# A change to a kernel

A Trainium2 kernel in raw Bass. Each change is traced through the code before it is run; then its result is given, and at the end why.

## The inputs

From the reference program:

~~~python
D_MODEL = 1024
BATCH = 1
SEQ = 256
DEPTH = 1
N_MIXERS = 2
ATT_HEADS = 8
ATT_HEAD_DIM = D_MODEL // ATT_HEADS
MOBA_BLOCK = 256
MOBA_TOPK = 3
MOBA_QUERY_CHUNK = 32
MLSTM_HEADS = 8
MLSTM_DV = D_MODEL // MLSTM_HEADS
MLSTM_DQK = MLSTM_DV // 2
MLSTM_CHUNK = 64
GATE_SOFTCAP = 15.0
D_FF = 4 * D_MODEL
RMS_EPS = 1e-6
N_ATTN_LAYERS = (DEPTH + N_MIXERS - 1) // N_MIXERS
N_MLSTM_LAYERS = DEPTH // N_MIXERS
DEPTH_2 = 2
CHUNK = 64
Q_BLOCK = 128
HEAD_DIM = 64
CONV_WIDTH = D_MODEL // 2
LRU_WIDTH = D_MODEL // 2
CONV_GROUPS = CONV_WIDTH // HEAD_DIM
LRU_HEADS = LRU_WIDTH // HEAD_DIM
SHORT_CONV_K = 3
LRU_CONV_K = 4
RG_C = 8.0
SB_HEADS = D_MODEL // HEAD_DIM
D_FF_2 = ((8 * D_MODEL // 3 + 255) // 256) * 256
N_MOD = 6
EPS = 1e-6
_drawn_inputs = setup_inputs
def setup_inputs(seed=0):
    out = dict(first_inputs(seed))
    for name, value in second_inputs(seed + 1).items():
        if name != "x":
            out[name + "_2"] = value
    return out
def setup_inputs(seed=0):
    import zlib
    import numpy as np
    out = dict(_drawn_inputs(seed))
    spreads = {}
    factors = {'l0_ada_b_2': 2.716,
     'l0_mix_norm_2': 8.0,
     'l0_conv_b_b_2': 64.0,
     'l0_rg_a_w_2': 3.487,
     'l0_rg_a_b_2': 64.0,
     'l0_rg_x_b_2': 64.0,
     'l0_ffn_norm_2': 64.0,
     'l1_ada_b_2': 4.141,
     'l1_mix_norm_2': 64.0,
     'l1_q_norm_2': 64.0,
     'l1_k_norm_2': 64.0,
     'l1_ffn_norm_2': 64.0,
     'l1_w_qkv_2': 2.669,
     'l1_w_out_2': 2.672}
    for name, (base, spread) in spreads.items():
        noise = np.random.default_rng([zlib.crc32(name.encode()), seed]).standard_normal(out[name].shape)
        drawn = base * np.exp(spread * noise) if base else spread * noise
        out[name] = __import__('jax').numpy.asarray(drawn.astype(out[name].dtype))
    for name, factor in factors.items():
        out[name] = (out[name] * factor).astype(out[name].dtype)
    return out
~~~

## The kernel

This version passes the check below. Parts that the changes do not touch are left out, as marked.

~~~python
from contextlib import ExitStack
import concourse.bass as bass
from concourse import mybir
F32 = mybir.dt.float32
F32R = mybir.dt.float32r
ALU = mybir.AluOpType
ACT = mybir.ActivationFunctionType
AX = mybir.AxisListType
P = 128
TOK = 256
NT = TOK // P
D = 1024
KB = D // P
CH = 512
HALF = 256
UNIT = 2048
PART = UNIT // 2
SLOTS = 4
# ... lines 19 to 29 left out
F_SG = 2816
NJ_MLP = F_MLP // CH
NJ_SG = F_SG // 256
SC = P + TOK
U_QKV1 = 0
U_WO1 = U_QKV1 + 12
U_MLP = U_WO1 + 4
U_WIN = U_MLP + 4 * NJ_MLP
U_WOUT0 = U_WIN + 10
U_SG0 = U_WOUT0 + 4
U_QKV2 = U_SG0 + 3 * NJ_SG
U_WOUT1 = U_QKV2 + 12
U_SG1 = U_WOUT1 + 4
# ... lines 43 to 62 left out
OUT_LO_FIRST = ((0, 0), (1, 0), (0, 1), (1, 1))
OUT_HI_FIRST = ((0, 1), (1, 1), (0, 0), (1, 0))
def plus(base, i, per):
    return base if i is None else i * per + base
def block_program(nc, a, out):
    ctx = ExitStack()
    with ctx:
# ... lines 70 to 73 left out
        def sem(name):
            return ctx.enter_context(nc.semaphore(name))
        w_raw = sb("w_raw", [P, SLOTS, PART])
        w_hi = sb("w_hi", [P, SLOTS, PART], F32R)
        w_lo = sb("w_lo", [P, SLOTS, PART], F32R)
# ... lines 79 to 82 left out
        xn = sb("xn", [P, NT, D])
        aT = sb("aT", [P, 2, KB, TOK], F32R)
        aT_hi, aT_lo = aT[:, 0, :, :], aT[:, 1, :, :]
        hT_hi = sb("hT_hi", [P, 4, TOK], F32R)
        hT_lo = sb("hT_lo", [P, 4, TOK], F32R)
# ... lines 88 to 118 left out
        SH_M, G_M, GATE_M, SH_F, G_F, GATE_F = (mod[:, c * D:(c + 1) * D] for c in range(6))
# ... lines 120 to 148 left out
        acc = ps("acc", [P, 4, CH])
# ... lines 150 to 156 left out
        last_h = aT_hi[:, 0:4, :], aT_lo[:, 0:4, :]
# ... lines 158 to 160 left out
        def pair_out(p):
            bank = acc[:, p // 2, :] if p < 4 else ub[:, p // 2 - 2, :]
            return bank[:, (p % 2) * TOK:(p % 2 + 1) * TOK]
        def out_pairs(n):
            b = slice(2 * n, 2 * n + 2)
            if n < 2:
# ... lines 167 to 177 stand in the diff
        def blocks_in(banks):
            return banks.rearrange("p a (b n) -> p a b n", n=TOK)
# ... lines 180 to 195 left out
        w_loaded = [sem(f"w_loaded{n}") for n in range(SLOTS)]
        hi_done = sem("hi_done")
# ... lines 198 to 204 stand in the diff
        ada_bias = sem("ada_bias")
        ada_used = sem("ada_used")
        ada_sum = sem("ada_sum")
        ada_out = sem("ada_out")
# ... lines 209 to 220 left out
        sq_half = sem("sq_half")
# ... lines 222 to 229 left out
        x_ready = sem("x_ready")
# ... lines 231 to 288 left out
        y_hi = sem("y_hi")
        y_lo = sem("y_lo")
# ... lines 291 to 304 left out
        SG_U = (U_SG0, U_SG1)
        S0 = {0: 0, 1: NJ_SG - 1}
        def parts_to(u, i=None, per=0):
            return plus(2 * u, i, 2 * per)
# ... lines 309 to 327 left out
            def down(u, w, row_block, i=None, per=0):
                for q in range(2):
                    load_part(2 * u + q, D, w[:, bass.ds(row_block + q, 1), :], i, per)
# ... lines 331 to 462 left out
        def _(pool):
# ... lines 464 to 502 left out
            for lo, n, q0 in ((0, P, 0), (P, TOK, P)):
                part = neg_dist[:, lo:lo + n]
# ... lines 505 to 531 left out
        def _(act):
# ... lines 533 to 537 left out
            def split_hi(u, i=None, per=0):
                if u >= U_END:
                    return
                for v in range(2 * u, 2 * u + 2):
# ... lines 542 to 550 stand in the diff
            n_sq = [0]
# ... lines 552 to 554 left out
            def half_rstd(t, h, first):
                n_sq[0] += 1
                act.wait_ge(sq_done, n_sq[0])
                act.wait_ge(var_done, first)
# ... lines 559 to 561 left out
            def half_square(t, h, src, done):
                act.activation(squares[:, t, h * CH:(h + 1) * CH], src, ACT.Square, scale=D ** -0.5,
                               accum_out=half_sums[:, 2 * t + h:2 * t + h + 1]).then_inc(done, 1)
            n_norm = [0]
            def norm(u, layer=None, parts=(0, 0, 0, 0)):
# ... lines 567 to 569 left out
                for t in range(NT):
                    act.wait_ge(x_ready, 2 * (k - 1) + t + 1)
# ... lines 572 to 629 left out
            for step, n in ATT_STEPS:
                if step == "H":
                    split_hi(U_QKV1 + n)
                elif step == "X":
# ... lines 634 to 636 left out
                    act.activation(silu_c[:, :], ub[:, 0, 64:64 + KB], ACT.Silu).then_inc(cols_done, 1)
# ... lines 638 to 655 left out
                elif step == "W":
                    act.wait_ge(pT_ready, n + 1)
                    act.activation(probT[:, n, :], tp[:, n % 2, 0:SC], ACT.Copy).then_inc(pT_copied, 1)
                elif step == "V":
                    act.wait_ge(o_ready, n + 1)
# ... lines 661 to 673 stand in the diff
                half_square(0, 1, x[:, 0, CH:D], sq_done)
                half_rstd(0, 1, 3)
                act.wait_ge(post_scaled, 2)
# ... lines 677 to 682 stand in the diff
                act.wait_ge(x_ready, 2)
                half_square(1, 1, x[:, 1, CH:D], sq_done)
# ... lines 685 to 688 left out
            def mlp_first(u):
                ada_parts(0, 2, 4)
                split_hi(u + 2)
                act.wait_ge(w_used, parts_to(u + 2))
# ... lines 693 to 695 left out
                act.activation(hT_hi[:, :, :].rearrange("p (a b) n -> p a b n", a=2), blocks_in(acc[:, 0:2, :]),
                               ACT.Copy).then_inc(hT_hi_done, 1)
            def mlp_slice(u, j, i=None):
                split_hi(u + 2, i, 8)
                split_hi(u + 3, i, 8)
                act.wait_ge(w_used, parts_to(u + 2, i, 8))
# ... lines 702 to 712 left out
                act.wait_ge(w_used, parts_to(u + 4, i, 8))
                act.wait_ge(act_h, plus(j + 1, i, 2))
                act.activation(hT_hi[:, :, :], gbuf, ACT.Square).then_inc(hT_hi_done, 1)
# ... lines 716 to 723 left out
            def win_norm(u):
                n_norm[0] += 1
                act.wait_ge(half_done, 1)
                half_square(0, 0, acc[:, 0, :], sq_half)
                act.wait_ge(tile0_done, 2)
# ... lines 729 to 731 left out
                half_square(0, 0, x[:, 0, 0:CH], sq_half)
# ... lines 733 to 745 stand in the diff
                act.wait_ge(x_ready, 4)
                half_square(1, 1, x[:, 1, CH:D], sq_done)
# ... lines 748 to 752 left out
            for step, n in LRU_STEPS:
# ... lines 754 to 778 left out
                elif step == "E":
                    act.wait_ge(w_used, parts_to(U_WIN + 2 * n + 2))
                    b = 4 * WIN_CHUNKS[n]
                    banks = ub[:, :, :] if n == 4 else acc[:, 2 * (n % 2):2 * (n % 2) + 2, :]
# ... lines 783 to 863 left out
            for step, n in STICK_STEPS:
# ... lines 865 to 893 left out
                elif step == "C":
                    act.wait_ge(wT_ready, n + 1)
                    act.activation(stick_wT[:, 2 * n:2 * n + 2, :], tp[:, :, 0:SC], ACT.Copy).then_inc(wT_copied, 1)
                elif step == "O":
                    act.wait_ge(so_ready, 2 * n + 2)
                    bank, hi, _ = out_pairs(n)
                    act.activation(hi, bank, ACT.Copy).then_inc(so_hi, 1)
# ... lines 901 to 903 left out
        def _(dve):
# ... lines 905 to 909 left out
            def split_lo(u, i=None, per=0):
                if u >= U_END:
                    return
                for v in range(2 * u, 2 * u + 2):
# ... lines 914 to 921 stand in the diff
                    split_lo(u)
            def bank_lo(dst, hi, bank):
                return dve.tensor_tensor(dst, bank, hi.bitcast(F32), ALU.subtract)
# ... lines 925 to 935 stand in the diff
            def norm_lo(t, q):
# ... lines 937 to 939 left out
                part = (slice(None), slice(4 * q, 4 * q + 4), slice(t * P, (t + 1) * P))
                bank_lo(aT_lo[part], aT_hi[part], norm_banks(k, t)[q].rearrange("p (b n) -> p b n", n=P)).then_inc(n_lo, 1)
# ... lines 942 to 951 left out
            def mlp_norm(u, g_post, g):
                dve.wait_ge(sq_half, 1)
# ... lines 954 to 1013 left out
            def gate(t, g, n=None):
                part = columns(n)
                chained(dve.tensor_tensor(xn[:, t, part], acc_tile(t)[:, part], g[:, part], ALU.mult))
            def add_gated(t, n=None):
                part = columns(n)
                return dve.tensor_tensor(x[:, t, part], x[:, t, part], xn[:, t, part], ALU.add)
            def gated(t, g, n=None):
                gate(t, g, n)
                return add_gated(t, n)
            def gated_out(n, u_end, g_mod):
                dve.wait_ge(half_done, n)
                gated(0, g_mod, 0).then_inc(x_ready, 1)
                dve.wait_ge(tile0_done, n + 1)
                gated(0, g_mod, 1).then_inc(x_ready, 1)
                dve.wait_ge(half_done, n + 1)
                gated(1, g_mod, 0).then_inc(x_ready, 1)
# ... lines 1030 to 1042 stand in the diff
                norm_lo(0, 0)
# ... lines 1044 to 1047 left out
                norm_lo(1, 1)
# ... lines 1049 to 1067 stand in the diff
                norm_lo(0, 1)
                norm_rows(1, g, shift)
                split_part(2 * u_end + 2)
                norm_lo(1, 0)
                split_part(2 * u_end + 3)
                norm_lo(1, 1)
            def ada(slot, loads, third, col, before, i=None, per=0, step=0, src=None, dst=None):
# ... lines 1075 to 1077 left out
                part = mod[:, third * UNIT:(third + 1) * UNIT] if dst is None else dst
                dve.scalar_tensor_tensor(part, ada_slot[slot] if src is None else src, silu_c[:, bass.ds(col, 1)], part,
                                         ALU.mult, ALU.add).then_inc(ada_used, 1)
            def ada_mix(n):
# ... lines 1082 to 1087 left out
                part = mod[:, n % 2 * D:(n % 2 + 1) * D]
# ... lines 1089 to 1095 left out
            def ada_gain(layer, c, out):
# ... lines 1097 to 1099 left out
                part = mod[:, c * D:(c + 1) * D]
# ... lines 1101 to 1410 left out
            for step, n in STICK_STEPS:
# ... lines 1412 to 1428 left out
                elif step == "O":
                    dve.wait_ge(so_hi, n + 1)
# ... lines 1431 to 1437 stand in the diff
        @block.tensor
        def _(pe):
# ... lines 1440 to 1453 stand in the diff
                        part_ready(2 * u + q, i, per)
                        for t in range(NT):
                            for k in range(2 * q, 2 * q + 2):
                                c = slice((k % 2) * CH, (k % 2 + 1) * CH)
                                for w in (w_hi, w_lo):
                                    pe.matmul(bank(t), op_hi[:, k, t * P:(t + 1) * P], w[:, (2 * u + q) % SLOTS, c],
                                              start=h == first and k == 0 and w is w_hi, stop=False)
                    pe.wait_ge(y_lo, lo_count)
                    for q in range(2):
                        for t in range(NT):
                            for k in range(2 * q, 2 * q + 2):
                                c = slice((k % 2) * CH, (k % 2 + 1) * CH)
                                last = pe.matmul(bank(t), op_lo[:, k, t * P:(t + 1) * P], w_hi[:, (2 * u + q) % SLOTS, c],
# ... lines 1467 to 1484 stand in the diff
                        last = project_tile(2 * u + q, t, 2 * q, bank(t), op_hi, op_lo, h == first and q == 0,
# ... lines 1486 to 1499 stand in the diff
                    def hi(t, n, k):
# ... lines 1501 to 1507 stand in the diff
                        pe.wait_ge(hT_lo_done, lo_count)
                    lo(0, 0, 0)
                    lo(0, 0, 1).then_inc(half_done, 1)
                    for k in range(2):
# ... lines 1512 to 1517 stand in the diff
                            last = lo(1, n, k)
                            if n == 1:
                                last.then_inc(w_used, 1)
                        if n == 0:
                            last.then_inc(half_done, 1)
                    return
                for k in range(2):
                    v = 2 * u + k
                    part_ready(v, i, per)
                    if lo_count and k == 0:
                        for t in range(NT):
                            for n in range(2):
                                down_block(v, 2 * h, t, n, first, False, lo=False)
                        pe.wait_ge(hT_lo_done, lo_count)
                        for t in range(NT):
                            for n in range(2):
# ... lines 1534 to 1543 stand in the diff
                    pe.wait_ge(xn_done, 4 * k + 2 * t + g + 1)
# ... lines 1545 to 1550 left out
            def project_T(u, h, banks, i=None, per=0):
                for q in range(2):
                    v = 2 * u + q
                    part_ready(v, i, per)
                    for f in range(2):
                        outp = banks[f][:, h * TOK:(h + 1) * TOK]
                        for k in range(4):
                            c, b = slice(k * HALF + f * P, k * HALF + (f + 1) * P), 4 * q + k
                            wh, wl = w_hi[:, v % SLOTS, c], w_lo[:, v % SLOTS, c]
                            pe.matmul(outp, wh, aT_hi[:, b, :], start=b == 0, stop=False)
                            pe.matmul(outp, wh, aT_lo[:, b, :], start=False, stop=False)
                            last = pe.matmul(outp, wl, aT_hi[:, b, :], start=False, stop=b == KB - 1)
                    last.then_inc(w_used, 1)
            def project_T_wide(u, banks, i=None, per=0):
                for q in range(2):
                    v = 2 * u + q
                    part_ready(v, i, per)
                    for f in range(2):
                        for k in range(4):
                            c, b = slice(k * HALF + f * P, k * HALF + (f + 1) * P), 4 * q + k
                            pe.matmul(banks[f], w_hi[:, v % SLOTS, c], aT[:, :, b, :], start=b == 0, stop=False)
# ... lines 1572 to 1628 stand in the diff
                    for t in range(NT):
                        q = (b % 2) * TOK + t * P
                        last = pe.transpose(out[:, b // 2, q:q + P], h[:, t, b * P:(b + 1) * P], ident[:, :])
# ... lines 1632 to 1639 stand in the diff
                    pe.wait_ge(cT_v, before)
# ... lines 1641 to 1649 left out
            for n in range(2):
# ... lines 1651 to 1657 stand in the diff
            def weights_T(h, w):
# ... lines 1659 to 1666 left out
            for step, n in ATT_STEPS:
                if step == "U" and 1 < n < 12:
# ... lines 1669 to 1672 left out
                    if 1 <= c < 4:
                        project_T(U_QKV1 + n, n % 2, [acc[:, 2 * (c % 2) + p, :] for p in range(2)])
                    else:
# ... lines 1676 to 1682 stand in the diff
                        pe.transpose(ub[:, 0, 16 * b:16 * b + N_ROWS], rows[:, b * P:(b + 1) * P], ident[0:N_ROWS, 0:N_ROWS])
                    pe.transpose(ub[:, 0, 64:64 + KB], c_rows[:, :], ident[0:KB, 0:KB]).then_inc(cols_T, 1)
# ... lines 1685 to 1714 left out
            tp_banks = tp[:, 0, :], tp[:, 1, :]
# ... lines 1716 to 1718 left out
            def rounded_sums(m, halves, n):
                pe.wait_ge(ada_lo, n)
                for i in range(2):
                    hi, lo = (part[i] for part in halves)
                    out = sum_bank(m + i) if len(hi.shape) == 2 else blocks_of_bank(sum_bank(m + i), hi.shape[-1])
                    pe.matmul(out, ones_r[:, :], hi, start=True, stop=False)
                    pe.matmul(out, ones_r[:, :], lo, start=False, stop=True).then_inc(ada_sum, 1)
            def blocks_of_bank(bank, n):
                return bank.rearrange("p (b n) -> p b n", n=n)
            def hT_halves():
                return [[part[:, i * CH:(i + 1) * CH] for i in range(2)] for part in hT_sums]
# ... lines 1730 to 1744 stand in the diff
                if j == 1:
# ... lines 1746 to 1758 left out
                    mlp_slice(2 + q, i)
# ... lines 1760 to 1771 stand in the diff
                    if n == 2:
                        pe.wait_ge(ada_out, 8)
# ... lines 1774 to 1780 left out
                    project_T(U_WIN + n, n % 2, ub_banks if c == 4 else [acc[:, 2 * (c % 2) + p, :] for p in range(2)])
# ... lines 1782 to 1792 stand in the diff
                    rounded_sums(8 + 2 * n, hT_halves(), n + 1)
# ... lines 1794 to 1797 left out
                elif step == "G":
# ... lines 1799 to 1802 left out
                    for b in range(LB):
                        last = pe.matmul(ub[:, b // 2, (b % 2) * TOK:(b % 2 + 1) * TOK], rg_w[:, n, b, :],
# ... lines 1805 to 1814 stand in the diff
                    if j > 1:
# ... lines 1816 to 1819 left out
                    else:
                        pe.wait_ge(h_ready, j0 + 1)
# ... lines 1822 to 1839 stand in the diff
                        f = slice(SB_DH * e, SB_DH * (e + 1))
# ... lines 1841 to 1849 left out
                return last
# ... lines 1851 to 1856 stand in the diff
                    project(U_QKV2 + n // 2, n // 2 % 2, lambda t: acc[:, 2 * (c % 2) + t, :], parts=(n % 2,))
                elif step == "P":
                    if n == 24:
                        pe.wait_ge(v_a, 4)
# ... lines 1861 to 1868 stand in the diff
                elif step == "S":
# ... lines 1870 to 1883 left out
                elif step == "V":
                    pe.wait_ge(v_a, 3 if n < 4 else 4)
                    pe.wait_ge(v_v, 3 if n < 4 else 4)
                    pe.wait_ge(wT_copied, n + 1)
# ... lines 1888 to 1894 stand in the diff
    "c_2", "l0_ada_w_2", "l0_ada_b_2", "l0_mix_norm_2", "l0_w_in_2", "l0_conv_a_w_2", "l0_conv_b_w_2",
# ... lines 1896 to 1913 left out
~~~

## The check

Each version is built for the chip and then run in the instruction-level simulator with its race detector on. The run must end, and the outputs must be finite and agree with the reference within bounds. A version can fail by a data race, a semaphore race, a deadlock, NaN or inf, wrong values, a read of memory that it has not written, or a refusal by the build. The simulator fills memory that was never written with NaN and refuses most reads of bytes that still belong to an earlier tile.

## Change 1, to the kernel above

~~~diff
--- before.py
+++ after.py
@@ -167,11 +167,25 @@
                 return acc[:, n, :].rearrange("p (b n) -> p b n", n=TOK), hT_hi[:, b, :], hT_lo[:, b, :]
             return ub[:, n - 2, :].rearrange("p (b n) -> p b n", n=TOK), aT_hi[:, b, :], aT_lo[:, b, :]
         def sum_bank(m):
+            if m in (18, 19):
+                return acc[:, 2 + m % 2, :]
             if m < 8:
                 return (tp[:, 1, :] if m < 4 else acc[:, 1, :], ub[:, 0, :], ub[:, 1, :], acc[:, 2, :])[m % 4]
             return (tp if m < 12 else ub)[:, m % 2, :]
         def flat(h):
             return h.rearrange("p b n -> p (b n)")
+        apart = {2 * u + 1: (flat(hT_hi[:, :, :]), flat(hT_lo[:, :, :])) if u == U_WO1 + 2 else
+                 (flat(aT_hi[:, 4:KB, :]), flat(aT_lo[:, 4:KB, :]))
+                 for u in (U_WO1 + 2, U_WIN - 2, U_WOUT0 + 2, U_QKV2 - 1, U_WOUT1 + 2)}
+        before_in_slot = {v + SLOTS: v - SLOTS for v in apart}
+        swapped = {2 * U_QKV2 + 1: 1, 2 * U_QKV2 + 3: -1}
+        before_in_slot.update({2 * U_QKV2 + 1: 2 * U_QKV2 - 5, 2 * U_QKV2 + 3: 2 * U_QKV2 - 3})
+        def slot_of(v):
+            return (v + 2 * swapped.get(v, 0)) % SLOTS
+        def rounded_part(v):
+            return apart[v][0] if v in apart else w_hi[:, slot_of(v), :]
+        def rest_part(v):
+            return apart[v][1] if v in apart else w_lo[:, slot_of(v), :]
         hT_sums = flat(hT_hi[:, :, :]), flat(hT_lo[:, :, :])
         def ada_of(j, t):
             return 3 * (j % 2) + t
@@ -198,7 +212,9 @@
         lo_done = sem("lo_done")
         w_used = sem("w_used")
         half_done = sem("half_done")
+        tile0_first = sem("tile0_first")
         tile0_done = sem("tile0_done")
+        tile1_gated = sem("tile1_gated")
         mix_loaded = [sem(f"mix_loaded{n}") for n in range(6)]
         mix_used = sem("mix_used")
         ada_loaded = [sem(f"ada_loaded{n}") for n in range(6)]
@@ -542,9 +558,11 @@
                     split_part(v, i, per)
             def split_part(v, i=None, per=0):
                 act.wait_ge(w_loaded[v % SLOTS], plus(16 * (v // SLOTS + 1), i, 16 * 2 * per // SLOTS))
-                if v >= SLOTS:
+                if v in before_in_slot:
+                    act.wait_ge(w_used, before_in_slot[v] + 1)
+                elif v >= SLOTS:
                     act.wait_ge(w_used, plus(v - SLOTS + 1, i, 2 * per))
-                act.activation(w_hi[:, v % SLOTS, :], w_raw[:, v % SLOTS, :], ACT.Copy).then_inc(hi_done, 1)
+                act.activation(rounded_part(v), w_raw[:, v % SLOTS, :], ACT.Copy).then_inc(hi_done, 1)
             def splits(u0, u1):
                 for u in range(u0, u1):
                     split_hi(u)
@@ -661,13 +679,13 @@
                     act.activation(aT_hi[:, n, :], o_bank[n][:, 0:TOK], ACT.Copy).then_inc(o_hi, 1)
             def mlp_norm(u):
                 n_norm[0] += 1
-                act.wait_ge(w_used, parts_to(u - 1))
+                act.wait_ge(tile0_first, 1)
                 half_square(0, 0, acc[:, 0, :], sq_half)
-                half_square(1, 0, acc[:, 2, :], sq_half)
                 act.wait_ge(tile0_done, 1)
                 half_square(0, 1, acc[:, 1, :], sq_done)
                 half_rstd(0, 1, 1)
-                split_part(2 * u + 2)
+                act.wait_ge(w_used, parts_to(u - 1))
+                half_square(1, 0, acc[:, 2, :], sq_half)
                 act.wait_ge(x_half, 1)
                 half_square(0, 0, x[:, 0, 0:CH], sq_half)
                 act.wait_ge(x_ready, 1)
@@ -677,6 +695,7 @@
                 half_square(1, 1, acc[:, 3, :], sq_done)
                 half_rstd(1, 1, 2)
                 norm_hi(1, 0)
+                split_part(2 * u + 2)
                 split_part(2 * u + 3)
                 act.wait_ge(x_half, 2)
                 half_square(1, 0, x[:, 1, 0:CH], sq_half)
@@ -733,13 +752,13 @@
                 act.wait_ge(x_ready, 3)
                 half_square(0, 1, x[:, 0, CH:D], sq_done)
                 half_rstd(0, 1, 6)
-                split_part(2 * u + 2)
                 act.wait_ge(w_used, parts_to(u))
                 half_square(1, 1, acc[:, 3, :], sq_half)
                 act.wait_ge(post_scaled, 4)
                 half_square(1, 0, acc[:, 2, :], sq_done)
                 half_rstd(1, 0, 7)
                 norm_hi(2, 0)
+                split_part(2 * u + 2)
                 split_part(2 * u + 3)
                 act.wait_ge(x_half, 4)
                 half_square(1, 0, x[:, 1, 0:CH], sq_half)
@@ -914,8 +933,7 @@
                     split_part(v, i, per)
             def split_part(v, i=None, per=0):
                 dve.wait_ge(hi_done, hi_count(v, i, per))
-                n = v % SLOTS
-                dve.tensor_tensor(w_lo[:, n, :], w_raw[:, n, :], w_hi[:, n, :].bitcast(F32),
+                dve.tensor_tensor(rest_part(v), w_raw[:, v % SLOTS, :], rounded_part(v).bitcast(F32),
                                   ALU.subtract).then_inc(lo_done, 1)
             def splits(u0, u1):
                 for u in range(u0, u1):
@@ -925,11 +943,13 @@
             n_norm, n_rstd = [0], [0]
             def norm_scale(t, g):
                 chained(dve.tensor_tensor(xn[:, t, :], x[:, t, :], g, ALU.mult))
-            def norm_rows(t, g, shift):
+            def norm_rows(t, g, shift, out=0):
                 n_rstd[0] += 1
                 dve.wait_ge(rstd_done, n_rstd[0])
                 src, op, by = (x[:, t, :], ALU.mult, g) if shift is None else (xn[:, t, :], ALU.add, shift)
                 for g in range(2):
+                    if out:
+                        dve.wait_ge(ada_out, out + g + 1)
                     c = slice(g * CH, (g + 1) * CH)
                     dve.scalar_tensor_tensor(xn[:, t, c], src[:, c], rstd[:, t:t + 1], by[:, c], ALU.mult,
                                              op).then_inc(xn_done, 1)
@@ -1030,13 +1050,18 @@
                 dve.wait_ge(w_used, parts_to(u_end))
                 gated(1, g_mod, 1).then_inc(x_ready, 1)
             def gated_norm(n, u_end, g_mod, g, shift):
+                dve.wait_ge(half_done, n)
+                gated(0, g_mod, 0)
                 dve.wait_ge(tile0_done, n + 1)
-                gated(0, g_mod).then_inc(x_ready, 1)
+                gated(0, g_mod, 1).then_inc(x_ready, 1)
                 dve.wait_ge(x_ready, 2 * n + 1)
                 norm_scale(0, g)
+                dve.wait_ge(half_done, n + 1)
+                dve.tensor_tensor(xn[:, 1, 0:CH], acc[:, 2, :], g_mod[:, 0:CH], ALU.mult).then_inc(tile1_gated, 1)
+                norm_rows(0, g, shift)
                 dve.wait_ge(w_used, parts_to(u_end))
-                gate(1, g_mod)
-                norm_rows(0, g, shift)
+                gate(1, g_mod, 1)
+                dve.wait_ge(tile1_gated, 1)
                 add_gated(1).then_inc(x_ready, 1)
                 dve.wait_ge(x_ready, 2 * n + 2)
                 norm_scale(1, g)
@@ -1049,19 +1074,18 @@
                 split_part(2 * u_end + 3)
             def gated_norm_halves(n, u_end, g_mod, g, shift, out):
                 split_part(2 * u_end)
-                dve.wait_ge(w_used, parts_to(u_end - 1))
-                for t in range(NT):
-                    gated(t, g_mod, 0)
+                dve.wait_ge(tile0_first, n // 2 + 1)
+                gated(0, g_mod, 0)
+                split_part(2 * u_end + 1)
                 dve.wait_ge(tile0_done, n + 1)
                 gated(0, g_mod, 1).then_inc(x_ready, 1)
                 dve.wait_ge(x_ready, 2 * n + 1)
                 norm_scale(0, g)
+                dve.wait_ge(w_used, parts_to(u_end - 1))
+                gated(1, g_mod, 0)
+                norm_rows(0, g, shift, out)
                 dve.wait_ge(w_used, parts_to(u_end))
                 gated(1, g_mod, 1).then_inc(x_ready, 1)
-                if out:
-                    dve.wait_ge(ada_out, out)
-                norm_rows(0, g, shift)
-                split_part(2 * u_end + 1)
                 dve.wait_ge(x_ready, 2 * n + 2)
                 norm_scale(1, g)
                 norm_lo(0, 0)
@@ -1431,7 +1455,7 @@
                     bank, hi, lo = out_pairs(n)
                     bank_lo(lo, hi, bank).then_inc(so_lo, 1)
             dve.wait_ge(ada_gain_done, 4)
-            gated_norm_halves(4, U_SG1, GATE_M, G_F, SH_F, 22)
+            gated_norm_halves(4, U_SG1, GATE_M, G_F, SH_F, 20)
             swiglu(1)
             dve.wait_ge(ada_out, 24)
             gated_out(5, U_END, gate_ffn)
@@ -1440,14 +1464,14 @@
             def part_ready(v, i=None, per=0):
                 pe.wait_ge(lo_done, plus(v + 1, i, 2 * per))
             def project_tile(v, t, k, outp, op_hi, op_lo, start, stop):
-                s, q = v % SLOTS, slice(t * P, (t + 1) * P)
+                wh, wl, q = rounded_part(v), rest_part(v), slice(t * P, (t + 1) * P)
                 for n in range(2):
                     c = slice(n * CH, (n + 1) * CH)
-                    pe.matmul(outp, op_hi[:, k + n, q], w_hi[:, s, c], start=start and n == 0, stop=False)
-                    pe.matmul(outp, op_hi[:, k + n, q], w_lo[:, s, c], start=False, stop=False)
-                    last = pe.matmul(outp, op_lo[:, k + n, q], w_hi[:, s, c], start=False, stop=stop and n == 1)
+                    pe.matmul(outp, op_hi[:, k + n, q], wh[:, c], start=start and n == 0, stop=False)
+                    pe.matmul(outp, op_hi[:, k + n, q], wl[:, c], start=False, stop=False)
+                    last = pe.matmul(outp, op_lo[:, k + n, q], wh[:, c], start=False, stop=stop and n == 1)
                 return last
-            def project(u, h, bank, i=None, per=0, first=0, operand=None, tile0=False, lo_count=0, parts=(0, 1)):
+            def project(u, h, bank, i=None, per=0, first=0, operand=None, lo_count=0, parts=(0, 1)):
                 op_hi, op_lo = operand or (aT_hi[:, 4 * h:4 * h + 4, :], aT_lo[:, 4 * h:4 * h + 4, :])
                 if lo_count:
                     for q in range(2):
@@ -1467,18 +1491,6 @@
                                                  start=False, stop=h != first and k == 3)
                         last.then_inc(w_used, 1)
                     return
-                if tile0:
-                    for t in range(NT):
-                        for q in range(2):
-                            if t == 0:
-                                part_ready(2 * u + q, i, per)
-                            last = project_tile(2 * u + q, t, 2 * q, bank(t), op_hi, op_lo, h == first and q == 0,
-                                                h != first and q == 1)
-                            if t == 1:
-                                last.then_inc(w_used, 1)
-                        if t == 0:
-                            last.then_inc(tile0_done, 1)
-                    return
                 for q in parts:
                     part_ready(2 * u + q, i, per)
                     for t in range(NT):
@@ -1486,14 +1498,15 @@
                                             h != first and q == 1)
                     last.then_inc(w_used, 1)
             def down_block(v, k, t, n, start, stop, lo=True, operand=(hT_hi, hT_lo)):
-                s, q, c = v % SLOTS, slice(t * P, (t + 1) * P), slice(n * CH, (n + 1) * CH)
+                wh, wl, q, c = rounded_part(v), rest_part(v), slice(t * P, (t + 1) * P), slice(n * CH, (n + 1) * CH)
                 outp = acc[:, 2 * t + n, :]
-                pe.matmul(outp, operand[0][:, k, q], w_hi[:, s, c], start=start, stop=False)
-                last = pe.matmul(outp, operand[0][:, k, q], w_lo[:, s, c], start=False, stop=False)
+                pe.matmul(outp, operand[0][:, k, q], wh[:, c], start=start, stop=False)
+                last = pe.matmul(outp, operand[0][:, k, q], wl[:, c], start=False, stop=False)
                 if lo:
-                    last = pe.matmul(outp, operand[1][:, k, q], w_hi[:, s, c], start=False, stop=stop)
+                    last = pe.matmul(outp, operand[1][:, k, q], wh[:, c], start=False, stop=stop)
                 return last
-            def down(u, h, i=None, per=0, first=False, lo_count=0, final=False, operand=(hT_hi, hT_lo)):
+            def down(u, h, i=None, per=0, first=False, lo_count=0, final=False, operand=(hT_hi, hT_lo),
+                     left=()):
                 if final:
                     for k in range(2):
                         part_ready(2 * u + k, i, per)
@@ -1501,7 +1514,7 @@
                         down_block(2 * u + k, 2 * h + k, t, n, False, False, lo=False, operand=operand)
                     def lo(t, n, k):
                         return pe.matmul(acc[:, 2 * t + n, :], operand[1][:, 2 * h + k, t * P:(t + 1) * P],
-                                         w_hi[:, (2 * u + k) % SLOTS, n * CH:(n + 1) * CH], start=False, stop=k == 1)
+                                         rounded_part(2 * u + k)[:, n * CH:(n + 1) * CH], start=False, stop=k == 1)
                     for n, k in ((0, 0), (0, 1)):
                         hi(0, n, k)
                     if lo_count:
@@ -1512,6 +1525,10 @@
                         hi(0, 1, k)
                     lo(0, 1, 0)
                     lo(0, 1, 1).then_inc(tile0_done, 1)
+                    if left:
+                        for n in range(2):
+                            last = down_block(2 * u - 1, left[0], 1, n, False, False, operand=operand)
+                        last.then_inc(w_used, 1)
                     for n in range(2):
                         for k in range(2):
                             hi(1, n, k)
@@ -1534,10 +1551,11 @@
                                 last = pe.matmul(acc[:, 2 * t + n, :], hT_lo[:, 2 * h, t * P:(t + 1) * P],
                                                  w_hi[:, v % SLOTS, n * CH:(n + 1) * CH], start=False, stop=False)
                     else:
-                        for t in range(NT):
+                        for t in range(1 if left and k == 1 else NT):
                             for n in range(2):
                                 last = down_block(v, 2 * h + k, t, n, first and k == 0, False, operand=operand)
-                    last.then_inc(w_used, 1)
+                    if not (left and k == 1):
+                        last.then_inc(w_used, 1)
             n_norm = [0]
             def norm_T(k, t):
                 for g, bank in enumerate(norm_banks(k, t)):
@@ -1572,57 +1590,61 @@
                             last = pe.matmul(banks[f][:, 0:TOK], w_lo[:, v % SLOTS, c], aT_hi[:, b, :], start=False,
                                              stop=b == KB - 1)
                     last.then_inc(w_used, 1)
-            def entry(u, banks, gated=False, ada_parts=0, before_T1=None, tile1_out=0):
+            def entry(u, banks, behind_T0, before_T1, gated=False, ada_parts=0, tile1_out=0):
                 k = n_norm[0]
                 n_norm[0] += 1
                 def products(t, p, op, w, begin=False, end=False):
                     v, blocks = 2 * u + p, 4 if gated else 2
+                    part = w(v)
                     for n in range(blocks):
                         b = 4 * (p % 2) + n if gated else 2 * p + n
                         out = banks[t][:, HALF * (p // 2):HALF * (p // 2 + 1)] if gated else banks[t]
                         width = HALF if gated else CH
-                        last = pe.matmul(out, op[:, b, t * P:(t + 1) * P], w[:, v % SLOTS, n * width:(n + 1) * width],
+                        last = pe.matmul(out, op[:, b, t * P:(t + 1) * P], part[:, n * width:(n + 1) * width],
                                          start=begin and n == 0, stop=end and n == blocks - 1)
                     return last
                 def half(t, p):
                     pe.wait_ge(n_hi, 4 * k + 2 * t + 1 + (p % 2 if gated else p // 2))
                 norm_T(k, 0)
+                behind_T0()
                 for t in range(NT):
-                    order = ((0, w_hi), (0, w_lo), (1, w_hi), (1, w_lo), (2, w_hi), (3, w_hi)) if gated else (
-                        (0, w_hi), (1, w_hi), (0, w_lo), (1, w_lo), (2, w_hi), (3, w_hi))
+                    hi, lo = rounded_part, rest_part
+                    order = ((0, hi), (0, lo), (1, hi), (1, lo), (2, hi), (3, hi)) if gated else (
+                        (0, hi), (1, hi), (0, lo), (1, lo), (2, hi), (3, hi))
                     if t == 1 and tile1_out:
                         pe.wait_ge(ada_out, tile1_out)
                     for p, w in order:
                         half(t, p)
-                        if t == 0 and w is w_hi:
+                        if t == 0 and w is hi:
                             pe.wait_ge(hi_done, hi_count(2 * u + p))
                         elif t == 0:
                             part_ready(2 * u + p)
-                        products(t, p, aT_hi, w, p == 0 and w is w_hi)
+                        products(t, p, aT_hi, w, p == 0 and w is hi)
                     if t == 0:
                         for p in range(4):
                             if p == 2:
                                 if ada_parts:
                                     pe.wait_ge(ada_out, ada_parts)
-                                if before_T1:
-                                    before_T1()
+                                before_T1()
                                 norm_T(k, 1)
                             pe.wait_ge(n_lo, 4 * k + 1 + (p % 2 if gated else p // 2))
-                            products(0, p, aT_lo, w_hi)
+                            products(0, p, aT_lo, rounded_part)
                     elif not gated:
                         pe.wait_ge(n_lo, 4 * k + 3)
                         for p in range(2):
-                            products(1, p, aT_lo, w_hi).then_inc(w_used, 1)
+                            products(1, p, aT_lo, rounded_part).then_inc(w_used, 1)
                     else:
                         for p in range(2):
                             pe.wait_ge(n_lo, 4 * k + 3 + p)
-                            products(1, p, aT_lo, w_hi).then_inc(w_used, 1)
+                            products(1, p, aT_lo, rounded_part).then_inc(w_used, 1)
                 pe.wait_ge(n_lo, 4 * k + 4)
                 for p in range(2, 4):
                     part_ready(2 * u + p)
-                    products(0, p, aT_hi, w_lo, end=p == 3)
-                    products(1, p, aT_hi, w_lo)
-                    products(1, p, aT_lo, w_hi, end=p == 3).then_inc(w_used, 1)
+                    products(0, p, aT_hi, rest_part, end=p == 3)
+                    products(1, p, aT_hi, rest_part)
+                    products(1, p, aT_lo, rounded_part, end=p == 3).then_inc(w_used, 1)
+            def no_sums():
+                return None
             def hidden_T(h, out):
                 n = h.shape[-1] // P
                 for b in range(n):
@@ -1632,8 +1654,41 @@
                 last.then_inc(h_T, 1)
             def out_unit(u, order, n, operand=None, lo_count=0, parts=(0, 1)):
                 c, h = order[n]
-                project(u + n, h, lambda t: acc[:, 2 * t + c, :], first=order[0][1], operand=operand, tile0=n == 3,
+                project(u + n, h, lambda t: acc[:, 2 * t + c, :], first=order[0][1], operand=operand,
                         lo_count=lo_count, parts=parts)
+            def out_last(u, order, lo_count=0):
+                v, h = 2 * u + 4, order[2][1]
+                op_hi, op_lo = aT_hi[:, 4 * h:4 * h + 4, :], aT_lo[:, 4 * h:4 * h + 4, :]
+                def tile(t, p):
+                    return project_tile(v + p, t, 2 * (p % 2), acc[:, 2 * t + p // 2, :], op_hi, op_lo, False, p % 2 == 1)
+                if lo_count:
+                    for p, t in ((0, 0), (0, 1), (1, 0)):
+                        part_ready(v + p)
+                        for n in range(2):
+                            for w in (rounded_part(v + p), rest_part(v + p)):
+                                pe.matmul(acc[:, 2 * t, :], op_hi[:, 2 * p + n, t * P:(t + 1) * P],
+                                          w[:, n * CH:(n + 1) * CH], start=False, stop=False)
+                    pe.wait_ge(y_lo, lo_count)
+                    for p, t in ((0, 0), (0, 1), (1, 0)):
+                        for n in range(2):
+                            last = pe.matmul(acc[:, 2 * t, :], op_lo[:, 2 * p + n, t * P:(t + 1) * P],
+                                             rounded_part(v + p)[:, n * CH:(n + 1) * CH], start=False,
+                                             stop=p == 1 and n == 1)
+                        if t == 1:
+                            last.then_inc(w_used, 1)
+                    last.then_inc(tile0_first, 1)
+                else:
+                    part_ready(v)
+                    tile(0, 0)
+                    tile(1, 0).then_inc(w_used, 1)
+                    part_ready(v + 1)
+                    tile(0, 1).then_inc(tile0_first, 1)
+                for p in (2, 3):
+                    part_ready(v + p)
+                    last = tile(0, p)
+                last.then_inc(tile0_done, 1)
+                for p in (1, 2, 3):
+                    tile(1, p).then_inc(w_used, 1)
             def chunk_T(ct, before):
                 if before:
                     pe.wait_ge(cT_a, before)
@@ -1651,7 +1706,7 @@
                 pe.matmul(acc[:, 2 + n, :], ones[0:1, :], gain[0:1, 0, n * CH:(n + 1) * CH], start=True,
                           stop=True).then_inc(gain_spread, 1)
             pe.wait_ge(consts, 2)
-            entry(U_QKV1, (acc[:, 0, :], acc[:, 1, :]))
+            entry(U_QKV1, (acc[:, 0, :], acc[:, 1, :]), no_sums, no_sums)
             def scores(h, q, k):
                 pe.matmul(ub[:, h % 2, 0:P], q[:, 0:P], k[:, 0:P], start=True, stop=True)
                 return pe.matmul(ub[:, h % 2, P:SC], q[:, P:TOK], k[:, :], start=True, stop=True)
@@ -1676,7 +1731,10 @@
                         project(U_QKV1 + n, n % 2, lambda t: acc[:, 2 * (c % 2) + t, :])
                 elif step == "U" and n >= 12:
                     pe.wait_ge(o_lo, 8 if n >= 14 else 4)
-                    out_unit(U_WO1, OUT_LO_FIRST, n - 12)
+                    if n < 14:
+                        out_unit(U_WO1, OUT_LO_FIRST, n - 12)
+                    elif n == 14:
+                        out_last(U_WO1, OUT_LO_FIRST)
                 elif step == "X":
                     pe.wait_ge(rows_loaded, 16 * 7)
                     for b in range(LB):
@@ -1730,15 +1788,15 @@
             def ada_sums(layer, n0, n1):
                 for n in range(n0, n1):
                     c, m = ADA_ORDER[layer][n], 12 * layer + n
-                    if m >= 8:
+                    if m >= 8 and m not in (18, 19):
                         pe.wait_ge(ada_out, m - 1)
                     of = mod_next if layer and c < 4 else mod
                     pe.matmul(sum_bank(m), ones[:, :], of[:, c * CH:(c + 1) * CH], start=True,
                               stop=True).then_inc(ada_sum, 1)
             pe.wait_ge(consts, 2)
             pe.wait_ge(mix_used, 16)
-            ada_sums(0, 0, 3)
-            entry(U_MLP, tp_banks, before_T1=lambda: ada_sums(0, 3, 4), tile1_out=1)
+            ada_sums(0, 0, 2)
+            entry(U_MLP, tp_banks, lambda: ada_sums(0, 2, 3), lambda: ada_sums(0, 3, 4), tile1_out=1)
             pe.wait_ge(ada_out, 4)
             def mlp_slice(j, i=None):
                 u = U_MLP + 4 * j - 2
@@ -1760,12 +1818,12 @@
             for j in range(NJ_MLP - 2, NJ_MLP):
                 mlp_slice(j)
             pe.wait_ge(hT_lo_done, NJ_MLP)
-            down(U_WIN - 2, 0, operand=last_h)
-            down(U_WIN - 1, 1, final=True, operand=last_h)
+            down(U_WIN - 2, 0, operand=last_h, left=(1,))
+            down(U_WIN - 1, 1, final=True, operand=last_h, left=(1,))
             pe.wait_ge(ada_used, 22)
             pe.wait_ge(post_scaled, 3)
-            ada_sums(0, 4, 7)
-            entry(U_WIN, (acc[:, 0, :], acc[:, 1, :]), before_T1=lambda: ada_sums(0, 7, 8), tile1_out=5)
+            ada_sums(0, 4, 6)
+            entry(U_WIN, (acc[:, 0, :], acc[:, 1, :]), lambda: ada_sums(0, 6, 7), lambda: ada_sums(0, 7, 8), tile1_out=5)
             for step, n in LRU_STEPS:
                 if step == "U" and 1 < n < 10:
                     c = n // 2
@@ -1782,11 +1840,12 @@
                 elif step == "U" and n >= 10:
                     if n == 10:
                         pe.wait_ge(lru_u, 2)
-                    y = 1 if n < 12 else 2
-                    if n % 2 == 0:
-                        pe.wait_ge(y_hi, y)
-                    out_unit(U_WOUT0, OUT_HI_FIRST, n - 10, (hT_hi, hT_lo) if n < 12 else None,
-                             lo_count=y if n % 2 == 0 else 0)
+                    if n in (10, 12):
+                        pe.wait_ge(y_hi, n // 2 - 4)
+                    if n < 12:
+                        out_unit(U_WOUT0, OUT_HI_FIRST, n - 10, (hT_hi, hT_lo), lo_count=1 - n % 2)
+                    elif n == 12:
+                        out_last(U_WOUT0, OUT_HI_FIRST, 2)
                 elif step == "S":
                     if n == 1:
                         pe.wait_ge(ada_out, 10)
@@ -1805,10 +1864,12 @@
                                          xr[:, b, :], start=True, stop=True)
                     last.then_inc(lru_gate, 1)
             pe.wait_ge(ada_used, 24)
-            ada_sums(1, 0, 4)
             def swiglu(layer):
                 u, j0, g0 = SG_U[layer], H0[layer], S0[layer]
-                entry(u, tp_banks, gated=True)
+                last_left = () if layer else (2 * ((NJ_SG - 2) % 2) + 1,)
+                m = 8 * layer
+                ada_sums(1, m, m + 2)
+                entry(u, tp_banks, lambda: ada_sums(1, m + 2, m + 3), lambda: ada_sums(1, m + 3, m + 4), gated=True)
                 pe.wait_ge(ada_out, (16, 24)[layer])
                 def one(j, i=None):
                     v = u + 3 * j - 1
@@ -1822,18 +1883,24 @@
                         hidden_T(sg_h, acc)
                     project_T_wide(v + 1, tp_banks, i, 6)
                     pe.wait_ge(hT_lo_done, plus(j0 + j, i, 2))
-                    down(v + 2, (j - 1) % 2, i, 6, first=j == 1)
+                    down(v + 2, (j - 1) % 2, i, 6, first=j == 1, left=last_left if i is None and j == NJ_SG - 1 else ())
                 one(1)
                 with pe.Fori(0, (NJ_SG - 3) // 2) as i:
                     for q in range(2):
                         one(2 + q, i)
                 one(NJ_SG - 1)
                 pe.wait_ge(hT_hi_done, j0 + NJ_SG)
-                down(u + 3 * NJ_SG - 1, (NJ_SG - 1) % 2, lo_count=j0 + NJ_SG, final=True)
+                down(u + 3 * NJ_SG - 1, (NJ_SG - 1) % 2, lo_count=j0 + NJ_SG, final=True, left=last_left)
             swiglu(0)
             pe.wait_ge(ada_used, 40)
-            ada_sums(1, 4, 8)
-            entry(U_QKV2, (acc[:, 0, :], acc[:, 1, :]), ada_parts=20)
+            ada_sums(1, 4, 6)
+            def last_sum():
+                pe.wait_ge(x_ready, 8)
+                ada_sums(1, 7, 8)
+            def third_sum():
+                pe.wait_ge(tile1_gated, 1)
+                ada_sums(1, 6, 7)
+            entry(U_QKV2, (acc[:, 0, :], acc[:, 1, :]), third_sum, last_sum, ada_parts=18)
             def pair_scores(p):
                 for q, k, lo in ((slice(0, P), slice(0, P), 0), (slice(P, TOK), slice(0, TOK), P)):
                     for e in range(2):
@@ -1851,6 +1918,8 @@
             for step, n in STICK_STEPS:
                 if step == "P" and n < 24:
                     c = n // 4
+                    if n == 4:
+                        pe.wait_ge(ada_out, 20)
                     if c >= 2 and n % 4 == 0:
                         pe.wait_ge(cT_a, C0["qkv2"] + c - 1)
                         pe.wait_ge(cT_v, C0["qkv2"] + c - 1)
@@ -1861,8 +1930,10 @@
                         pe.wait_ge(v_v, 4)
                     if n in (24, 28):
                         pe.wait_ge(so_lo, 2 if n == 24 else 4)
-                    out_unit(U_WOUT1, OUT_LO_FIRST, n // 2 - 12, (hT_hi, hT_lo) if n < 28 else None,
-                             parts=(n % 2,))
+                    if n < 28:
+                        out_unit(U_WOUT1, OUT_LO_FIRST, n // 2 - 12, (hT_hi, hT_lo), parts=(n % 2,))
+                    elif n == 28:
+                        out_last(U_WOUT1, OUT_LO_FIRST)
                 elif step == "T":
                     pe.wait_ge(chunk_v, T0["qkv2"] + n + 1)
                     chunk_T(T0["qkv2"] + n, 0)
@@ -1888,7 +1959,6 @@
                     if n >= 4:
                         pe.wait_ge(z_beta, 8)
                     pair_weighted(n).then_inc(so_ready, 1)
-            ada_sums(1, 8, 12)
             swiglu(1)
 _INPUTS = [
     "x", "norm_mix_pre", "norm_mix_post", "norm_ffn_pre", "norm_ffn_post", "w_up", "w_down", "attn_w_qkv", "attn_w_o",
~~~

### Trace

1. Hunks in diff order.
- `sum_bank`: m 18 and 19 move to acc banks 2 and 3.
- `apart`, `before_in_slot`, `swapped`, `slot_of`, `rounded_part`, `rest_part`: five weight parts are rounded into halves of hT or aT, and two QKV2 parts swap slots.
- New semaphores `tile0_first` and `tile1_gated`.
- ACT and DVE `split_part`: new destinations and new w_used thresholds.
- `mlp_norm`, `win_norm`: `split_part(2 * u + 2)` moves after `norm_hi`, and the waits are reordered.
- `norm_rows` gains an `out` wait per half. `gated_norm` and `gated_norm_halves` are reordered.
- PE: `project_tile` and `down_block` use the part helpers, the tile0 branch is removed, `down` gains `left`, `entry` gains callbacks, and `out_last` is new.
- Callers: WO1, WOUT0 and WOUT1 end with `out_last`. Sums are split between callbacks, and the last `ada_sums(1, 8, 12)` moves into `swiglu`.

2. Semaphore counts of `out_last`. With v = 2u+4, w_used comes from tile(1,0), then from tile(1,1), tile(1,2) and tile(1,3): four increments, as four parts need. For WO1, `act.wait_ge(w_used, parts_to(u - 1))` is 2·U_WO1+6, reached by tile(1,1), when acc bank 2 is complete. `tile0_first` rises once per call, so it goes 1, 2, 3; `mlp_norm` waits for 1, and `n // 2 + 1` for n = 2, 4 gives 2, 3. The counts agree.

3. `left` in `down`. The earlier unit increments once at k=0 and skips k=1. The final unit increments after the left block, then for (n=1, k=0) and (n=1, k=1). The total is four over two units. half_done runs 1,2 (MLP), 3,4 (SG0), 5,6 (SG1); gated_norm with n=3 waits for 3 and 4. This closes.

4. Slot reuse after an apart part. For v = 2·U_WIN-3, part v+4 waits for `before_in_slot[v] + 1` = v-3, so v-4, the last user of that w_hi slot, is finished. `v` itself waits for w_used v-3 = 2·U_WIN-6. Its destination aT[4:8] was read by the last up projection, units U_WIN-6 and U_WIN-5, whose parts end at count 2·U_WIN-8. That is below the wait. The operand `last_h` is aT[0:4], so the halves are disjoint. In `win_norm`, `norm_hi(2, 0)` comes after `w_used, parts_to(u)`, so aT is not overwritten before the left block reads it. Closed.

5. U_WOUT0+2. `OUT_HI_FIRST` = ((0,1),(1,1),(0,0),(1,0)). Units 0 and 1 use operand hT. `out_last` takes h = order[2][1] = 0, hence aT[0:4]. The apart part is in aT[4:8]. WIN's reads of it are over, since the split waits for w_used 2·U_WOUT0+2. Closed.

6. U_WO1+2. `OUT_LO_FIRST` = ((0,0),(1,0),(0,1),(1,1)). Here h = 1, hence operand aT[4:8], while the apart part is in hT. No overlap with the operand; any earlier use of hT in the attention would be in left-out lines.

7. U_WOUT1+2. Does its apart buffer avoid its operand? The ternary names hT only for `u == U_WO1 + 2`, so v = 2·U_WOUT1+5 gets `flat(aT_hi[:, 4:KB, :])` and `flat(aT_lo[:, 4:KB, :])`. The call is `out_last(U_WOUT1, OUT_LO_FIRST)`, so h = 1 and `op_hi = aT_hi[:, 4:8, :]`, `op_lo = aT_lo[:, 4:8, :]`. The writers of the operand are in `out_pairs(n)`: `b = slice(2 * n, 2 * n + 2)` and, for n ≥ 2, `aT_hi[:, b, :], aT_lo[:, b, :]`, which is blocks 4:6 for n=2 and 6:8 for n=3. The attention output and the rounded weight part therefore occupy the same bytes, 4 blocks × 256 = 1024 columns, all of them.

8. Does an order exist that saves it? `out_last` uses `tile(0, 1)`, whose stationary operand is op_hi[:, 2:4] = aT_hi[:, 6:8] and whose moving operand is `rounded_part(v + 1)` = aT_hi[:, 4:8]. One instruction needs both contents at once, so on no schedule are both right.

9. Is any access unordered? The ACT split of v waits for its load and for w_used ≥ v-3 = 2·U_WOUT1+2, that is, unit 0 used. Unit 0 needs `so_lo` 2 only.
- If the split stands after the O steps on ACT: DVE's `bank_lo(lo, hi, bank)` for n=3 reads aT_hi[6:8] after so_hi 4, and the split writes it without waiting for so_lo 4. PE's `tile(0, 0)` and `tile(1, 0)` read aT_hi[4:6] after `part_ready(v)` of the previous part, with no wait for the split of the apart part and none of the split for them.
- If it stands before: ACT's O write waits for so_ready (shown), while DVE's rest subtraction reads `rounded_part(v)` in the same bytes. No printed ACT wait in that step names lo_done.
Either placement leaves a write against a read on another engine. The Trainium skill's architecture page states that engines run in parallel and synchronise only through semaphores, so nothing else orders them.

10. Remaining places, briefly. `sum_bank(18)` is acc bank 2; `third_sum` waits for tile1_gated, which follows the DVE read of that bank. `last_sum` waits for x_ready 8, after the gate of acc bank 3. `add_gated` waits for tile1_gated 1 for its own write. The swap of 2·U_QKV2+1 and +3 gives `slot_of` (v+2)%4 and (v-2)%4, so the two exchange slots 1 and 3; their waits are for 2·U_QKV2-4 and 2·U_QKV2-2, matching the earlier users of those slots. Operands stay F32R in SBUF with 1024 columns. No further fault appears.

11. Weighing. The collision at U_WOUT1+2 is certain in its bytes. Its results would be wrong values, but the unordered ACT write against DVE or PE accesses is met earlier, while those instructions run, and the detector is on. Should the hidden positions of the splits happen to order every access, wrong values would remain. The forecast is a data race on aT blocks 4 to 7 during the last output projection.

Verdict before the run: it fails with a data race (chance of passing: 5 in 100).

### Result

The version failed with a data race.

~~~text
RaceCondition: Single-core race (core 0)
WRITE(w_hi) without proper synchronization with prior op READ(w_hi) which is DVE instruction #521, but this WRITE is only synchronized with DVE instructions through #519.
Prior Instruction I-3319 : DVE TensorTensor wait:S[hi_done]>=194 out=[dt.float32r@w_lo_set+3072:[[4096, 128], [1, 1024]]] in=[dt.float32@w_raw_set+1024:[[4096, 128], [1, 1024]], dt.float32@w_hi_set+3072:[[4096, 128], [1, 1024]]] op=AluOpType.subtract  update:S[lo_done]++1
Current Instruction I-1886 : ACT Activation wait:S[w_used]>=192 out=[dt.float32r@w_hi_set+3072:[[4096, 128], [1, 1024]]] in=[dt.float32@w_raw_set+3072:[[4096, 128], [1, 1024]], 0, 1, 0] func=ActivationFunctionType.Copy  update:S[hi_done]++1
~~~

## Trying a fix

DVE I-3319 waits for `hi_done` 194: part 193, `2 * U_QKV2 + 3`, whose raw data is in slot 1 and whose rounded part `slot_of` puts in slot 3. ACT I-1886 writes slot 3 from raw slot 3 after `w_used` 192, the default `v - SLOTS + 1` of part 195. That covers part 191, which the swap moved to slot 1. The `before_in_slot.update` line omits slot 3's next user. Part 195 must wait for 194, which PE posts after `part_ready(193)` and its last read. Part 197 already waits for 194; its slot's predecessor is 191. Ordering the writer keeps the swap. Step 7's overlap is also real: `apart` puts part `2 * U_WOUT1 + 5` over operand blocks 4 to 7. Blocks 0 to 3 are likely free, whereas unit 1 still reads hT.

~~~diff
--- before.py
+++ after.py
@@ -178,7 +178,9 @@
                  (flat(aT_hi[:, 4:KB, :]), flat(aT_lo[:, 4:KB, :]))
                  for u in (U_WO1 + 2, U_WIN - 2, U_WOUT0 + 2, U_QKV2 - 1, U_WOUT1 + 2)}
+        apart[2 * U_WOUT1 + 5] = flat(aT_hi[:, 0:4, :]), flat(aT_lo[:, 0:4, :])
         before_in_slot = {v + SLOTS: v - SLOTS for v in apart}
         swapped = {2 * U_QKV2 + 1: 1, 2 * U_QKV2 + 3: -1}
-        before_in_slot.update({2 * U_QKV2 + 1: 2 * U_QKV2 - 5, 2 * U_QKV2 + 3: 2 * U_QKV2 - 3})
+        before_in_slot.update({2 * U_QKV2 + 1: 2 * U_QKV2 - 5, 2 * U_QKV2 + 3: 2 * U_QKV2 - 3,
+                               2 * U_QKV2 + 5: 2 * U_QKV2 + 3})
         def slot_of(v):
             return (v + 2 * swapped.get(v, 0)) % SLOTS
~~~

Count 194 ends `entry(U_QKV2, ...)`, after PE's last use of part 193, so both DVE's and PE's reads precede the write. By the split of part 194 every `n_hi` of that entry is already posted, so the later wait should close no cycle. The final output part no longer overlaps its operand, and the next `norm_hi` writes follow PE transposes issued after `out_last`. The main risk is a left-out use of aT blocks 0 to 3 during the STICK steps, or another hidden fault. Chance of passing: 70 in 100.

The patched version passed the check.

The run confirms the patched version in the simulator; it was not run on a chip. The added wait cures the fault with no more order than slot 3 needs, and keeps the swap. The `apart` line was not tested alone, and taking aT blocks 0 to 3 as free was a guess at left-out lines. "The final output part" is not exact: that part is `2 * U_WOUT1 + 5`, and `2 * U_WOUT1 + 7` is the last.

## Why change 1 failed

The deciding rule, from the code, is that a slot's overwrite must wait for that slot's last holder. Before the change each part kept `v % SLOTS`, so the default `v - SLOTS + 1` counted that holder's use. A chip would be exposed too: engines are ordered only by semaphores (the Trainium skill's architecture page). For the aT overlap, a rounded part must not share bytes with its own operand.

The trace in hindsight. The forecast of a data race was right, but its cause was wrong: steps 7 to 9 blamed aT blocks 4 to 7, while the message names w_hi.

Step 10 decided the miss. It checked the waits of the two swapped parts correctly, then said "No further fault appears" without checking the next part to enter their slots.

Step 11's "data race on aT blocks 4 to 7 during the last output projection" is false as the first failure, which comes earlier, in QKV2. The overlap of steps 7 and 8 is real in the code, but its failure was not run. The patched version lacks it. Step 9 rested on left-out split positions.

To carry over. When a change permutes buffer slots for a few items, check the next item to enter each permuted slot as well as the permuted items: its wait must cover the last use of the slot's actual last holder.
